# A change to a kernel

A Trainium2 kernel in raw Bass. Each change is traced through the code before it is run; then its result is given, and at the end why.

## The inputs

From the reference program:

~~~python
D_MODEL = 1024
BATCH = 1
SEQ = 256
DEPTH = 1
HEAD_DIM = 64
DSA_HEADS = 16
DSA_KV_DIM = 64
IDX_HEADS = 8
IDX_DIM = 32
DSA_TOPK = 256
NSA_HEADS = 16
NSA_KV_HEADS = 2
NSA_GROUP = NSA_HEADS // NSA_KV_HEADS
CMP_BLOCK = 32
CMP_STRIDE = 16
SEL_BLOCK = 64
SEL_TOPN = 4
WINDOW = 512
SSD_INNER = 2 * D_MODEL
SSD_HEAD_DIM = 64
SSD_HEADS = SSD_INNER // SSD_HEAD_DIM
SSD_GROUPS = 4
SSD_HPG = SSD_HEADS // SSD_GROUPS
SSD_STATE = 128
SSD_CONV_DIM = SSD_INNER + 2 * SSD_GROUPS * SSD_STATE
CONV_WIDTH = 4
SSD_CHUNK = 128
D_FF = 4 * D_MODEL
Q_BLOCK = 128
EPS = 1e-6
NEG = -1e30
IN_SPLITS = (DSA_HEADS * HEAD_DIM, DSA_KV_DIM, DSA_KV_DIM, IDX_HEADS * IDX_DIM, IDX_DIM, IDX_HEADS,
             NSA_HEADS * HEAD_DIM, 6 * NSA_KV_HEADS * HEAD_DIM, 3 * NSA_HEADS,
             SSD_INNER, SSD_CONV_DIM, SSD_HEADS, 3 * D_MODEL)
D_IN = sum(IN_SPLITS)
DEPTH_2 = 2
EPS_RMS = 1e-6
EPS_LN = 1e-5
W_CONV = D_MODEL
CONV_K = 31
W_POOL = D_MODEL
POOL_WINDOWS = (2, 4, 8, 16)
def setup_inputs(seed=0):
    out = dict(first_inputs(seed))
    for name, value in second_inputs(seed + 1).items():
        if name != "x":
            out[name + "_2"] = value
    return out
def setup_inputs(seed=0):
    import zlib
    import numpy as np
    out = dict(_drawn_inputs(seed))
    spreads = {}
    factors = {'dsa_q_norm': 8.0,
     'dsa_k_norm': 8.0,
     'nsa_q_norm': 8.0,
     'nsa_k_norm': 8.0,
     'nsa_cmp_pos': 8.0,
     'ssd_conv_b': 3.809,
     'ssd_d': 6.833,
     'ssd_norm_g': 5.202,
     'norm2_g': 3.207,
     'norm_even_2': 7.798,
     'conv_a_b_2': 61.642,
     'ln_a_g_2': 64.0,
     'ln_a_b_2': 64.0,
     'pool_b_2': 31.372,
     'pool_scale_2': 2.826,
     'norm_odd_2': 39.04,
     'conv_c_b_2': 36.08,
     'b_rg_2': 195.674,
     'b_ig_2': 64.0,
     'final_norm_2': 23.088}
    for name, (base, spread) in spreads.items():
        noise = np.random.default_rng([zlib.crc32(name.encode()), seed]).standard_normal(out[name].shape)
        drawn = base * np.exp(spread * noise) if base else spread * noise
        out[name] = jnp.asarray(drawn.astype(out[name].dtype))
    for name, factor in factors.items():
        out[name] = (out[name] * factor).astype(out[name].dtype)
    return out
~~~

## The kernel

This version passes the check below. Parts that the changes do not touch are left out, as marked.

~~~python
from contextlib import ExitStack
import concourse.bass as bass
from concourse import mybir
F32 = mybir.dt.float32
F32R = mybir.dt.float32r
ALU = mybir.AluOpType
ACT = mybir.ActivationFunctionType
AX = mybir.AxisListType
P = 128
S = 256
NT = S // P
D = 1024
KD = D // P
HD = 64
NEG = -1e30
MARK = -3e38
TOPK = 64
SCALE = HD ** -0.5
N_CMP = 15
SSD_H = 32
FFC = 4 * D // P
LRU_H = 12
CONV_K = 31
WINDOWS = (2, 4, 8, 16)
RING = 5
HIS = 3
AHEAD = 2
TOK = 408
TOK_IW, TOK_NG, TOK_DT, TOK_DV, TOK_VS, TOK_VW = 0, 8, 56, 88, 152, 280
COLUMNS = [("norm1", 8), ("dq_g", 1), ("dk_g", 1), ("nq_g", 1), ("nk_g", 3), ("cmp_pos", 64),
           ("ssd_cw", 96), ("ssd_cb", 24), ("ssd_d", 16), ("ssd_g", 16), ("norm2", 8),
           ("even_g", 8), ("even_cw", 248), ("even_cb", 8), ("ln_g", 8), ("ln_b", 8), ("pool_b", 8),
           ("pool_s", 8), ("odd_g", 8), ("odd_cw", 48), ("odd_cb", 12), ("b_rg", 12), ("b_ig", 12),
           ("lam", 12), ("final_g", 8)]
AT, _n = {}, 0
for _name, _w in COLUMNS:
    AT[_name] = _n
    _n += _w
NCOLS = _n
PHASES = [("iq", 2, 8), ("ik", 1, 8), ("dk", 1, 8), ("kc", 1, 8), ("vc", 1, 8), ("ks", 1, 8), ("kw", 1, 8),
          ("dq", 8, 8), ("nq", 8, 8), ("xbc", 24, 8), ("sz", 16, 8), ("mg", 24, 8),
          ("br_dsa", 8, 8), ("br_nsa", 8, 8), ("br_ssd", 8, 16), ("w_out", 8, 8),
          ("ff1", 32, 8), ("ff2", 8, 32), ("val_glu", 16, 8), ("b_val", 8, 8), ("b_gate", 8, 8),
          ("a_gate", 8, 8), ("pool", 8, 2), ("even_yb", 8, 8), ("even_ya", 8, 8), ("xr", 12, 8), ("gate", 12, 8),
          ("rg_ig", 24, 1), ("odd_out", 8, 12)]
ON_VECTOR = {"br_dsa", "br_nsa", "br_ssd", "w_out", "ff2", "even_yb", "even_ya", "odd_out"}
PLAIN = {"br_dsa", "br_nsa", "b_val", "pool", "rg_ig"}
XT, HH, HL, DQ, NQ, SZ, XB, MGA, MGB, XD = 0, 8, 16, 24, 32, 40, 56, 80, 88, 96
KCP, DK, KC, VC, KS, KW = 40, 44, 45, 46, 47, 48
WTOK, HF0 = 56, 69
WCMP = 80
RL, IDX = 96, 100
IQ, IKZ = 112, 114
XW, HST = 112, 116
HF = 116
FFH, FFL, FFR, FFS = 24, 56, 88, 92
UB, VA, TA, AC, GA, GB, BV, DP, YA, YB, YAL, YBL, SQ = 24, 33, 41, 49, 57, 65, 73, 82, 90, 98, 106, 33, 114
XC, U2, TI, GG, LA, R2, W1, LYH, LYL = 24, 36, 48, 60, 72, 84, 96, 36, 72
ARENA = 124
def schedule():
    out = []
    jobs = {name: [("job", name, i) for i in range(n)] for name, n, _ in PHASES}
    def squared(q, projections):
        for c, job in enumerate(projections):
            out.extend([job, ("nsq", q, c)])
            if c >= 1:
                out.append(("nsum", q, c - 1))
        out.extend([("nsum", q, 7), ("norm", q)])
    out += [("nsq", 0, c) for c in range(8)] + [("nsum", 0, c) for c in range(8)] + [("norm", 0)] + [("split", "h0", c) for c in range(8)] + [("fills",), ("tok", 0), ("tok", 1)]
    for name in ("iq", "ik", "dk", "kc", "vc", "ks", "kw"):
        out += jobs[name]
    out += [("cmp_in",), ("cmp_mm",)]
    out += [("qsq", 0), ("qsq", 1), ("qap", 0), ("qsq", 2), ("qap", 1), ("qsq", 3), ("qap", 2), ("qap", 3)]
    for n, job in enumerate(jobs["dq"] + jobs["nq"]):
        out.append(job)
        if n >= 1:
# ... lines 77 to 106 left out
    at = 0
# ... lines 108 to 135 left out
    pool, a_gate, even_yb = jobs["pool"], jobs["a_gate"], jobs["even_yb"]
    val_glu, b_val = jobs["val_glu"], jobs["b_val"]
# ... lines 138 to 160 left out
    xr, rg_ig = jobs["xr"], jobs["rg_ig"]
# ... lines 162 to 170 left out
    for j in range(12):
        out.append(jobs["gate"][j])
        if j < 3:
            out += [("lru", 6 + 2 * j), ("lru", 7 + 2 * j)]
# ... lines 175 to 180 left out
        if j >= 4:
            out.append(("scanout", j - 4))
    for h in range(9, 12):
        out += [("scan", h), ("scanout", h - 1)]
    out += [("scanout", 11)] + [("split", "ly", c) for c in range(12)]
    squared(4, jobs["odd_out"])
    out.append(("store",))
    at, splits = 0, {}
    order = [s for s in out if s[0] == "job"]
    starts = []
    for s in order:
        starts += [s] * {name: k for name, _, k in PHASES}[s[1]]
    units = len(starts) // 8
    for u in range(units):
        if starts[8 * u][1] not in PLAIN:
            splits.setdefault(("tok", 0) if u < AHEAD else starts[8 * (u - AHEAD)], []).append(("wsplit", u))
    final = []
    for s in out:
        final += splits.get(s, []) + [s]
    out = final
    assert len(set(out)) == len(out)
    return out
def psum_tenants(steps):
    turns = {"proj": [], "score": [], "turn": [], "pv": [], "mean": []}
    where = {}
    def add(group, key, readers):
        where[key] = (group, len(turns[group]))
        turns[group].append(readers)
    for s in steps:
        k = s[0]
        if k == "job":
            add("proj", s, "D" if s[1] in ON_VECTOR else "A")
        elif k in ("tok", "cmp_mm", "idx", "cbt", "st"):
            add("score", s, "A")
        elif k in ("sA", "pA"):
# ... lines 216 to 221 left out
        elif k in ("vcmp", "pT", "sB", "btr"):
# ... lines 223 to 229 left out
        elif k in ("norm", "qsq", "acum", "ynorm"):
# ... lines 231 to 236 left out
def program(nc, x_t, w_stream, w_tok, w_cmp, cols, rows, out):
# ... lines 238 to 241 left out
    at = 0
# ... lines 243 to 257 left out
    with ExitStack() as ctx:
        def sb(name, shape):
            return ctx.enter_context(nc.sbuf_tensor(name, shape, F32))
        def psum(name, shape):
            return ctx.enter_context(nc.psum_tensor(name, shape, F32))
        sems = {}
        def sem(name):
            if name not in sems:
                sems[name] = ctx.enter_context(nc.semaphore(name))
            return sems[name]
        def under(name, shape, back):
            return nc.alloc_sbuf_tensor_at(name, shape, F32R, offset=nc.sbuf_base - back)
        arena = sb("arena", [P, ARENA, S])
        arena_r = [under(f"arena_r{c}", [P, 4, S], (ARENA - c) * S * 4) for c in range(0, ARENA, 4)]
        ring = sb("ring", [P, RING, 8, P])
        ring_lo = under("ring_lo", [P, RING, 8, P], RING * 8 * P * 4)
        ring_hi = ctx.enter_context(nc.sbuf_tensor("ring_hi", [P, HIS, 8, P], F32R))
        par = sb("par", [P, NCOLS])
        row = sb("row", [P, 2 * SSD_H])
        tok = sb("tok", [P, NT, TOK])
        sbuf_s = sb("sbuf_s", [P, 4, 512])
        sbuf_t = sb("sbuf_t", [P, 2, 512])
        raw = sb("raw", [P, 3, 3 + S])
        th = sb("th", [P, 3, S])
        sqb = sb("sqb", [P, 2, S])
        root = sb("root", [P, 2, S])
        rinv = sb("rinv", [P, S])
        kk_d = sb("kk_d", [P, 2, S])
        kk_s = sb("kk_s", [P, 2, 2, S])
        kk_w = sb("kk_w", [P, 2, 2, S])
        kk_c = sb("kk_c", [P, 2, 2, 32])
        kcr = sb("kcr", [P, 2, 2, 32])
        vcl = sb("vcl", [P, 4, P])
        pc = arena[:, RL:RL + 2, :].rearrange("p c s -> p (c s)").rearrange("p (h n) -> p h n", n=32)
        ec = arena[:, RL + 2, :].rearrange("p (h n) -> p h n", n=16)
        rq = sb("rq", [P, 64])
        pct = arena[:, IQ:IQ + 4, :].rearrange("p (t c) s -> p t (c s)", t=NT)
        bmt = kk_d[:, :, :].rearrange("p a s -> p (a s)").rearrange("p (g n) -> p g n", g=4)
        cbt = kk_s[:, :, :, :].rearrange("p t a s -> p t (a s)")
        caus = sb("caus", [P, NT, S])
        jneg = sb("jneg", [P, P])
        dmask = arena[:, IDX + 2:IDX + 4, :]
        ident = sb("ident", [P, P])
        ones = sb("ones", [P, P])
        mean_d = sb("mean_d", [P, P])
        mean_h = sb("mean_h", [P, P])
        upper = sb("upper", [P, P])
        cneg = sb("cneg", [P, NT, 16])
        cvis = sb("cvis", [P, NT, 16])
        icnt = sb("icnt", [P, 4, 16])
        small = sb("small", [P, 64])
        gates = sb("gates", [P, NT, 48])
        sp = sb("sp", [P, 6, 76])
        dta = sb("dta", [P, 64])
        ea = sb("ea", [P, 32])
        ac = sb("ac", [P, 96])
        dec = sb("dec", [P, 32])
        half = sb("half", [P, 160])
        m8 = sb("m8", [P, 8])
        srow = sb("srow", [P, 4, 8])
        crow = row[:, 0:48].rearrange("p (r h) -> p r h", r=3)
        ytmp = pct[:, 0, 0:2 * P].rearrange("p (c i) -> p c i", c=2)
        wtmp = kk_w[:, :, :, :].rearrange("p a b s -> p a (b s)")[:, :, 0:272]
        bank = {"proj": [psum(f"p_proj{i}", [P, 512]) for i in range(3)],
                "score": [psum(f"p_score{i}", [P, 512]) for i in range(2)],
                "turn": [psum("p_turn", [P, 512])]}
        bank["pv"] = [psum("p_pv", [P, 512])]
        bank["mean"] = [psum("p_mean", [P, 512])]
        filled = {g: sem(f"{g}_filled") for g in turns}
        read = {(g, e): sem(f"{g}_read_{'act' if e == 'A' else 'dve'}") for g in turns for e in "AD"}
        w_in = [sem(f"w_in{i}") for i in range(RING)]
        def A(c, n=1):
            return arena[:, c, :] if n == 1 else arena[:, c:c + n, :]
        def R(c):
            return arena_r[c // 4][:, c % 4, :]
        def flat(c, n):
            return arena[:, c:c + n, :].rearrange("p c s -> p (c s)")
        wtok = flat(WTOK, 13)[:, 0:8 * TOK].rearrange("p (k n) -> p k n", k=8)
        wcmp = flat(WCMP, 8).rearrange("p (v m e) -> p v m e", v=2, m=16)
# ... lines 337 to 342 left out
        def col(name, i=0):
            return par[:, AT[name] + i:AT[name] + i + 1]
        def slot(key):
            g, n = where[key]
            return bank[g][n % slots[g]][:, 0:256 if g == "mean" else 512]
        def turn(key):
            return where[key][1]
        def readers_done(eng, key):
            g, n = where[key]
            prev = n - slots[g]
            if prev >= 0:
                for e in turns[g][prev]:
                    eng.wait_ge(read[g, e], sum(e in r for r in turns[g][:prev + 1]))
        def was_read(eng, key, reader="A"):
            g, n = where[key]
            eng.wait_ge(read[g, reader], sum(reader in r for r in turns[g][:n + 1]))
        parts = {"y": (lambda c: A(SZ + c), lambda c: R(XB + c), lambda c: R(XD + c), "yf_ready", "P"),
                 "mix": (lambda c: A(MGA + c), lambda c: R(HH + c), lambda c: R(HL + c), "mixf_ready", "P"),
                 "ff": (lambda c: A(FFS + c % 4), lambda c: R(FFH + c), lambda c: R(FFL + c), "ffs_ready", "D"),
                 "ya": (lambda c: A(SQ + c), lambda c: R(YA + c), lambda c: R(YAL + c), "yaf_ready", "P"),
                 "yb": (lambda c: A(GB + c), lambda c: R(YB + c), lambda c: R(YBL + c), "ybf_ready", "P"),
                 "ly": (lambda c: A(GG + c), lambda c: R(LYH + c), lambda c: R(LYL + c), "lyf_ready", "P")}
        for q in range(4):
            src = HF0 if q == 0 else HF
            parts[f"h{q}"] = (lambda c, src=src: A(src + c), lambda c: R(HH + c), lambda c: R(HL + c),
                              "hf_ready", "P")
        def source_count(tag, c):
            return c + 1 + (8 * int(tag[1]) if tag[0] == "h" else 0)
        split_units = [s[1] for s in steps if s[0] == "wsplit"]
        hi_slot = {u: n % HIS for n, u in enumerate(split_units)}
        hi_before = {u: split_units[n - HIS] if n >= HIS else None for n, u in enumerate(split_units)}
        hi_turn = {u: n + 1 for n, u in enumerate(split_units)}
        unit_of = {}
        for s in order:
            for b in range(first[s], first[s] + blocks[s]):
                unit_of.setdefault(b // 8, s[1])
        def on_gpsimd(u):
            if unit_of[u] in ("val_glu", "b_gate", "a_gate", "even_yb", "xr", "gate"):
                return True
            if unit_of[u] in ("xbc",):
                return hi_turn[u] % 3 > 0
            return hi_turn[u] % 2 == 0
        lo_turn = {}
        for side in (True, False):
            for n, u in enumerate([u for u in split_units if on_gpsimd(u) == side]):
                lo_turn[u] = n + 1
        def remainder(eng, u):
            eng.wait_ge(sem("w_hi_ready"), hi_turn[u])
            return eng.tensor_tensor(ring_lo[:, u % RING, :, :].rearrange("p k n -> p (k n)"),
                                     ring[:, u % RING, :, :].rearrange("p k n -> p (k n)"),
                                     ring_hi[:, hi_slot[u], :, :].rearrange("p k n -> p (k n)").bitcast(F32),
                                     ALU.subtract)
        def part_remainder(eng, tag, c):
            src, hi, lo, _, _ = parts[tag]
            eng.wait_ge(sem(f"hi_{tag}"), c + 1)
            return eng.tensor_tensor(lo(c), src(c), hi(c).bitcast(F32), ALU.subtract)
        qn = [(A(DK), S, 52), (A(KS), S, 54), (A(KW), S, 55),
              (kcr[:, 0, :, :].rearrange("p g n -> p (g n)"), 64, 53)]
        def soft(i):
            if i < 16:
                return i // 8, i % 8, kk_d[:, :, :], DQ, dmask, TOK_DV, None
            u, kind = (i - 16) // 2, (i - 16) % 2
            t, c = u // 8, u % 8
            g = c // 4
            kk = (kk_w if kind else kk_s)[:, g, :, :]
            return t, c, kk, NQ, caus, (TOK_VW if kind else TOK_VS) + 64 * g, kind + 1
        CONSTS, ZEROS = 6 + 4 * 16, 22
        SMALL_ZEROS = 14
        block = ctx.enter_context(nc.Block())
        @block.sync
        def _(sp_eng):
            sp_eng.dma_start(arena[:, XT:XT + 8, :], x_t).then_inc(sem("x_in"), 16)
            sp_eng.dma_start(par[:, :], cols).then_inc(sem("par_in"), 16)
            sp_eng.dma_start(wtok, w_tok).then_inc(sem("wtok_in"), 16)
            for u in range(n_units):
                if u >= RING:
                    sp_eng.wait_ge(filled["proj"], used[u - RING])
                sp_eng.dma_start(ring[:, u % RING, :, :].rearrange("p k n -> p (k n)"),
                                 w_stream[u]).then_inc(w_in[u % RING], 16)
            sp_eng.wait_ge(sem("hf_ready"), 40)
            sp_eng.dma_start(out, arena[:, HF:HF + 8, :]).then_inc(sem("stored"), 16)
            sp_eng.wait_ge(sem("stored"), 16)
        @block.gpsimd
        def _(pool):
            consts = sem("consts")
            counts, last = {}, []
            def note(semaphore):
                n = str(semaphore.name)
                counts[n] = counts.get(n, 0) + 1
                last[:] = [semaphore, counts[n]]
            def settle():
                if last:
                    pool.wait_ge(*last)
            def link(ins):
                ins.then_inc(sem("pool_chain"), 1)
                note(sem("pool_chain"))
                settle()
            n = [0]
            def const(ins):
                ins.then_inc(consts, 1)
                note(consts)
                n[0] += 1
# ... lines 445 to 462 left out
            for s in steps:
# ... lines 464 to 484 left out
                elif k == "uE":
# ... lines 486 to 490 left out
                    if t == 1:
                        e = sbuf_t[:, i % 2, :].rearrange("p (h i) -> p h i", h=4)
                        link(pool.tensor_tensor(e, e, A(XB + 20 + g)[:, P:S].unsqueeze(1).to_broadcast([P, 4, P]),
                                                ALU.mult))
                    if i == 0:
                        was_read(pool, ("cbt", 1))
                    pool.tensor_tensor(
                        l, l, cbt[:, t, P * g:P * g + P].unsqueeze(1).to_broadcast([P, 4, P]),
                        ALU.mult).then_inc(sem("m_ready"), 1); note(sem("m_ready"))
                elif k == "job" and s[1] == "mg":
                    j = s[2]
                    was_read(pool, s)
                    gate = A((MGA if j < 8 else MGB) + j % 8)
                    pool.tensor_scalar(gate, gate, 0.5, 0.5, ALU.mult, ALU.add)\
                        .then_inc(sem("mg_ready"), 1); note(sem("mg_ready"))
                elif k == "wsplit" and on_gpsimd(s[1]):
                    remainder(pool, s[1]).then_inc(sem("w_lo_pool"), 1); note(sem("w_lo_pool"))
                elif k == "split" and parts[s[1]][4] == "P":
                    part_remainder(pool, s[1], s[2]).then_inc(sem(f"lo_{s[1]}"), 1)
                    note(sem(f"lo_{s[1]}"))
                elif k == "pads":
                    was_read(pool, ("job", "ff2", 7), "D")
                    pool.memset(ub[:, :, 0:30], 0.0).then_inc(sem("pads_ready"), 1); note(sem("pads_ready"))
                    pool.memset(bv[:, :, 0:16], 0.0).then_inc(sem("pads_ready"), 1); note(sem("pads_ready"))
                elif k == "winsum":
                    c = s[1]
                    g, w = c // 2, WINDOWS[c // 2]
                    was_read(pool, ("job", "b_val", c))
                    if c == 0:
                        pool.wait_ge(sem("pads_ready"), 2)
                    src, reach, flip = bv[:, c, :], 1, 0
                    while reach < w:
                        dst = wtmp[:, flip, :]
                        lo = 2 * reach - 1
                        link(pool.tensor_tensor(dst[:, lo:272], src[:, lo:272], src[:, lo - reach:272 - reach],
# ... lines 526 to 532 left out
        def _(act):
# ... lines 534 to 536 left out
            def note(semaphore):
                n = str(semaphore.name)
                counts[n] = counts.get(n, 0) + 1
                last[:] = [semaphore, counts[n]]
            def settle():
                if last:
                    act.wait_ge(*last)
            def link(ins):
                ins.then_inc(sem("act_chain"), 1)
                note(sem("act_chain"))
                settle()
            def take(key):
                act.wait_ge(filled[where[key][0]], turn(key) + 1)
                return slot(key)
            act.wait_ge(sem("zeros"), SMALL_ZEROS)
            ths = [0]
            for s in steps:
# ... lines 554 to 557 left out
                elif k == "tok":
                    ps = take(s)
                    act.activation(tok[:, s[1], :], ps[:, 0:TOK], ACT.Copy).then_inc(read["score", "A"], 1); note(read["score", "A"])
                elif k == "softplus":
                    act.wait_ge(read["score", "A"], 2)
# ... lines 563 to 566 left out
                    act.wait_ge(sem("abs_ready"), 1)
                    act.activation(sp[:, 1, :], sp[:, 1, :], ACT.Exp, scale=-1.0).then_inc(sem("expabs_ready"), 1); note(sem("expabs_ready"))
                elif k == "acum":
                    ps = take(s)
                    act.activation(ac[:, :], ps[:, 0:96], ACT.Copy).then_inc(read["mean", "A"], 1); note(read["mean", "A"])
                    act.wait_ge(sem("decarg_ready"), 1)
                    act.activation(dec[:, :], dec[:, :], ACT.Exp).then_inc(sem("dec_ready"), 1); note(sem("dec_ready"))
# ... lines 574 to 613 left out
                elif k == "pT":
                    act.activation(pct[:, s[1], :], take(s), ACT.Copy).then_inc(read["turn", "A"], 1)
                elif k == "sE":
                    i = s[1]
# ... lines 618 to 625 left out
                elif k == "sB":
# ... lines 627 to 629 left out
                    if i >= 2:
                        act.wait_ge(sem("pv_done"), i - 1)
                    act.activation(sbuf_t[:, i % 2, 0:256 * (t + 1)], ps[:, 0:256 * (t + 1)], ACT.Copy)\
                        .then_inc(read["turn", "A"], 1); note(read["turn", "A"])
                elif k == "sC" and s in where:
                    i = s[1]
                    t, c, _, q, _, _, _ = soft(i)
                    act.wait_ge(sem("pv_done"), i + 1)
                    act.activation(A(q + c)[:, P * t:P * t + P], slot(s)[:, 0:P], ACT.Copy)\
                        .then_inc(read["pv", "A"], 1); note(read["pv", "A"])
# ... lines 640 to 649 left out
                elif k == "cbt":
                    ps = take(s)
                    act.activation(cbt[:, s[1], :], ps, ACT.Copy).then_inc(read["score", "A"], 1); note(read["score", "A"])
                elif k == "st":
                    g = s[1]
                    ps = take(s)
                    act.activation(hst[:, 512 * g:512 * g + 512], ps, ACT.Copy).then_inc(read["score", "A"], 1); note(read["score", "A"])
                elif k == "uE":
                    i = s[1]
                    if i >= 8:
                        key = ("uA", i)
                        ps = take(key)
                        was_read(act, key, "D")
                        if i == 8:
                            act.wait_ge(sem("pv_done"), 48)
                        elif i >= 10:
                            act.wait_ge(sem("pv_done"), 48 + i - 1)
                        act.activation(sbuf_t[:, i % 2, :], ps, ACT.Exp).then_inc(read["score", "A"], 1)
                        note(read["score", "A"])
                    act.wait_ge(sem("seg_ready"), i + 1)
                    l = sbuf_s[:, i % 4, :]
                    act.activation(l, l, ACT.Exp).then_inc(sem("l_ready"), 1); note(sem("l_ready"))
                elif k == "wsplit":
                    u = s[1]
                    act.wait_ge(w_in[u % RING], 16 * (u // RING + 1))
                    if hi_before[u] is not None:
                        act.wait_ge(filled["proj"], used[hi_before[u]])
                    act.activation(ring_hi[:, hi_slot[u], :, :].rearrange("p k n -> p (k n)"),
                                   ring[:, u % RING, :, :].rearrange("p k n -> p (k n)"), ACT.Copy)\
                        .then_inc(sem("w_hi_ready"), 1); note(sem("w_hi_ready"))
                elif k == "split":
                    _, tag, c = s
                    src, hi, lo, ready, _ = parts[tag]
                    act.wait_ge(sem(ready), source_count(tag, c))
                    act.activation(hi(c), src(c), ACT.Copy).then_inc(sem(f"hi_{tag}"), 1)
                    note(sem(f"hi_{tag}"))
                elif k == "ynorm":
                    ps = take(s)
                    act.activation(root[:, 0, :], ps, ACT.Sqrt, bias=small[:, 0:1], scale=0.5).then_inc(read["mean", "A"], 1); note(read["mean", "A"])
                elif k == "ln":
                    ps = take(s)
                    act.activation(root[:, 1, :], ps, ACT.Copy).then_inc(read["mean", "A"], 1); note(read["mean", "A"])
                elif k == "lnv":
                    ps = take(s)
                    act.activation(root[:, 0, :], ps, ACT.Sqrt, bias=small[:, 1:2]).then_inc(read["mean", "A"], 1); note(read["mean", "A"])
                elif k == "lnout":
                    c = s[1]
                    act.wait_ge(sem("ln_z"), c + 1)
                    link(act.activation(A(AC + c), A(AC + c), ACT.Identity, bias=half[:, 8 + c:9 + c],
                                        scale=half[:, c:c + 1]))
                    act.activation(A(SQ + c), A(AC + c), ACT.Tanh).then_inc(sem("ln_tanh"), 1); note(sem("ln_tanh"))
                elif k == "lru":
# ... lines 702 to 710 left out
                elif k == "job" and s[1] not in ON_VECTOR:
# ... lines 712 to 715 left out
                    if name == "pool":
                        act.activation(A(HF + j), ps, ACT.Identity, bias=half[:, 56 + j:57 + j],
                                       scale=col("pool_s", j)).then_inc(done, 1); note(done)
                    elif name == "iq":
                        act.activation(A(IQ + j), ps, ACT.Copy).then_inc(done, 1); note(done)
                    elif name == "ik":
                        act.wait_ge(sem("zeros"), ZEROS)
# ... lines 723 to 725 left out
                    elif name in ("dk", "kc", "vc", "ks", "kw"):
                        to = {"dk": DK, "kc": KC, "vc": VC, "ks": KS, "kw": KW}[name]
                        act.activation(A(to), ps, ACT.Copy).then_inc(done, 1); note(done)
                    elif name in ("dq", "nq"):
                        n = j if name == "dq" else 8 + j
# ... lines 731 to 742 left out
                    elif name == "mg":
                        if j >= 16:
                            was_read(act, ("job", "br_nsa", j - 16), "D")
                        act.activation(A((MGA if j < 8 else MGB) + j % 8), ps, ACT.Tanh, scale=0.5).then_inc(done, 1); note(done)
                    elif name == "ff1":
                        if j >= 4:
                            act.wait_ge(sem("ffs_ready"), j - 3)
                        act.activation(A(FFR + j % 4), ps, ACT.Relu).then_inc(done, 1); note(done)
                    elif name == "val_glu":
                        c = j // 2
                        if j % 2 == 0:
                            act.activation(A(VA + c), ps, ACT.Copy, scale=0.5).then_inc(done, 1); note(done)
                        else:
                            act.activation(A(TA + c), ps, ACT.Tanh, scale=0.5).then_inc(done, 1); note(done)
                    elif name == "b_val":
                        if j == 0:
                            act.wait_ge(sem("pads_ready"), 2)
                        act.activation(A(DP + j), ps, ACT.Copy)
                        act.activation(bv[:, j, 16:16 + S], ps, ACT.Copy, scale=1.0 / WINDOWS[j // 2]).then_inc(done, 1); note(done)
                    elif name in ("sz", "a_gate", "b_gate", "gate"):
                        to = {"sz": SZ, "a_gate": GA, "b_gate": GB, "gate": GG}[name]
# ... lines 764 to 770 left out
                        if b >= 3:
                            act.wait_ge(sem("gated"), b - 2)
                        act.activation(th[:, b % 3, :], ps, ACT.Tanh, scale=0.5).then_inc(done, 1); note(done)
                    elif name == "rg_ig":
                        h = j // 2
                        if j % 2 == 0:
                            link(act.activation(A(U2 + h), ps, ACT.Tanh, bias=half[:, 16 + h:17 + h], scale=0.5))
                            act.activation(A(U2 + h), A(U2 + h), ACT.Tanh, bias=half[:, 40 + h:41 + h],
                                           scale=half[:, 40 + h:41 + h]).then_inc(done, 1); note(done)
                        else:
                            act.activation(A(TI + h), ps, ACT.Tanh, bias=half[:, 28 + h:29 + h], scale=0.5)\
                                .then_inc(done, 1); note(done)
        @block.vector
        def _(dve):
            counts, last = {}, []
            def note(semaphore):
                n = str(semaphore.name)
                counts[n] = counts.get(n, 0) + 1
                last[:] = [semaphore, counts[n]]
            def settle():
                if last:
                    dve.wait_ge(*last)
            def link(ins):
                ins.then_inc(sem("dve_chain"), 1)
                note(sem("dve_chain"))
                settle()
            def pair(ins):
                ins.then_inc(sem("dve_chain"), 1)
                note(sem("dve_chain"))
                dve.wait_ge(sem("dve_chain"), counts[str(sem("dve_chain").name)] - 1)
            def take(key):
                dve.wait_ge(filled[where[key][0]], turn(key) + 1)
                return slot(key)
            zeros = [0]
            def fill(ap, value):
                dve.memset(ap, value).then_inc(sem("zeros"), 1)
                note(sem("zeros"))
                zeros[0] += 1
# ... lines 809 to 826 left out
            link(dve.tensor_scalar(half[:, 16:40], par[:, AT["b_rg"]:AT["b_rg"] + 24], 0.5, None, ALU.mult))
            link(dve.tensor_scalar(half[:, 64:160], par[:, AT["ssd_cw"]:AT["ssd_cw"] + 96], 0.5, None, ALU.mult))
            link(dve.tensor_scalar(par[:, AT["ssd_cb"]:AT["ssd_cb"] + 24], par[:, AT["ssd_cb"]:AT["ssd_cb"] + 24],
                                   0.5, None, ALU.mult))
            link(dve.tensor_tensor(half[:, 56:64], par[:, AT["pool_b"]:AT["pool_b"] + 8],
                                   par[:, AT["pool_s"]:AT["pool_s"] + 8], ALU.mult))
            link(dve.tensor_tensor(half[:, 52:53], col("dk_g"), col("dq_g"), ALU.mult))
            link(dve.tensor_scalar(half[:, 53:56], par[:, AT["nk_g"]:AT["nk_g"] + 3], col("nq_g"), None, ALU.mult))
            sq = sem("sq_ready")
            ths = [0]
            for s in steps:
                k = s[0]
                settle()
                if k == "nsq":
                    _, q, c = s
                    h = HF0 if q == 0 else HF
                    if q == 0 and c == 0:
                        dve.wait_ge(sem("x_in"), 16)
                    dve.tensor_tensor(A(h + c), A(XT + c), A(XT + c), ALU.mult).then_inc(sq, 1); note(sq)
                elif k == "norm":
                    q = s[1]
                    h = HF0 if q == 0 else HF
                    was_read(dve, s)
                    link(dve.reciprocal(rinv[:, :], root[:, 0, :]))
                    g = ("norm1", "norm2", "even_g", "odd_g", "final_g")[q]
                    for c in range(8):
                        dve.scalar_tensor_tensor(out=A(h + c), in0=A(XT + c), scalar=col(g, c), in1=rinv[:, :],
                                                 op0=ALU.mult, op1=ALU.mult).then_inc(sem("hf_ready"), 1)
                        note(sem("hf_ready"))
                elif k == "wsplit" and not on_gpsimd(s[1]):
                    remainder(dve, s[1]).then_inc(sem("w_lo_dve"), 1); note(sem("w_lo_dve"))
                elif k == "split" and parts[s[1]][4] == "D":
                    part_remainder(dve, s[1], s[2]).then_inc(sem(f"lo_{s[1]}"), 1)
                    note(sem(f"lo_{s[1]}"))
                elif k == "ffsq":
                    j = s[1]
                    was_read(dve, ("job", "ff1", j))
                    if j >= 4:
                        dve.wait_ge(sem("hi_ff"), j - 3)
                    dve.tensor_tensor(A(FFS + j % 4), A(FFR + j % 4), A(FFR + j % 4), ALU.mult)\
                        .then_inc(sem("ffs_ready"), 1); note(sem("ffs_ready"))
                elif k == "fills":
                    for tile in (kcr, raw, kk_d, kk_s, kk_w, kk_c, vcl):
                        fill(tile[:], 0.0)
                    fill(ikz, 0.0)
                    assert zeros[0] == ZEROS
                elif k == "softplus":
                    dve.wait_ge(sem("zeros"), ZEROS)
                    was_read(dve, ("tok", 1))
                    dve.wait_ge(sem("row_in"), 16)
                    for t in range(NT):
                        dve.tensor_tensor(sp[:, 0, 32 * t:32 * t + 32], tok[:, t, TOK_DT:TOK_DT + 32], row[:, 0:32],
                                          ALU.add)
                    link(dve.tensor_scalar(sp[:, 0, 64:76], par[:, AT["lam"]:AT["lam"] + 12], -1.0, None, ALU.mult))
                    dve.scalar_tensor_tensor(out=sp[:, 1, :], in0=sp[:, 0, :], scalar=-1.0, in1=sp[:, 0, :],
                                             op0=ALU.mult, op1=ALU.max)\
# ... lines 883 to 1066 left out
                elif k == "uA":
# ... lines 1068 to 1071 left out
                    if i >= 4:
                        dve.wait_ge(sem("pv_done"), 48 + i - 3)
                    else:
                        dve.wait_ge(sem("pv_done"), 48)
                    dve.tensor_tensor(x, ps, ac[:, 32 * t + 4 * hq:32 * t + 4 * hq + 4].unsqueeze(2)
                                      .to_broadcast([P, 4, P]), ALU.subtract).then_inc(read["score", "D"], 1); note(read["score", "D"])
# ... lines 1078 to 1080 left out
                elif k == "uB":
                    i = s[1]
                    t, hq = i // 8, i % 8
                    dve.wait_ge(sem("pv_done"), 48 + i + 1)
                    ps = slot(s)
                    if i == 0:
# ... lines 1087 to 1202 left out
        def _(pe):
            pe.wait_ge(sem("zeros"), SMALL_ZEROS)
            for s in steps:
# ... lines 1206 to 1314 left out
                elif k == "sC":
# ... lines 1316 to 1326 left out
                    for h in range(2):
                        for kt in range(t + 1):
                            n = 2 * kt + h
                            mm = pe.matmul(ps[64 * h:64 * h + 64, 0:P], tok[:, kt, v:v + 64],
                                           sbuf_t[:, i % 2, P * n:P * n + P], start=(gate is None and kt == 0),
                                           stop=(kt == t and gate in (None, 2)), skip_group_check=True)
                    mm.then_inc(sem("pv_done"), 1)
                elif k == "xtr":
                    i = s[1]
# ... lines 1336 to 1371 left out
                elif k == "uB":
# ... lines 1373 to 1379 left out
                    for h in range(4):
# ... lines 1381 to 1384 left out
                        if t == 1:
                            mm = pe.matmul(o, hst[:, 64 * head:64 * head + 64], sbuf_t[:, i % 2, P * h:P * h + P],
                                           start=False, stop=True, skip_group_check=True)
                    mm.then_inc(sem("pv_done"), 1)
                elif k == "ynorm":
                    readers_done(pe, s)
# ... lines 1391 to 1404 left out
                elif k == "job":
# ... lines 1406 to 1427 left out
                        rhs = [A(XC + j // 2)]
                    else:
                        rhs = [(parts[tag][1](c), parts[tag][2](c)) for c in range(n)]
                    for c in range(n):
                        b = b0 + c
                        u = b // 8
                        if name in PLAIN:
                            if b % 8 == 0:
                                pe.wait_ge(w_in[u % RING], 16 * (u // RING + 1))
                            mm = pe.matmul(slot(s)[:, 0:S], ring[:, u % RING, b % 8, :], rhs[c],
                                           start=(c == 0), stop=(c == n - 1))
                        else:
                            if j == 0:
                                pe.wait_ge(sem(f"lo_{tag}"), c + 1)
                            if b % 8 == 0:
                                pe.wait_ge(sem("w_lo_pool" if on_gpsimd(u) else "w_lo_dve"), lo_turn[u])
                            w_hi, w_lo = ring_hi[:, hi_slot[u], b % 8, :], ring_lo[:, u % RING, b % 8, :]
                            hi, lo = rhs[c]
                            pe.matmul(slot(s)[:, 0:S], w_hi, hi, start=(c == 0), stop=False)
                            pe.matmul(slot(s)[:, 0:S], w_hi, lo, start=False, stop=False)
                            mm = pe.matmul(slot(s)[:, 0:S], w_lo, hi, start=False, stop=(c == n - 1))
                        if b % 8 == 7 or c == n - 1:
                            mm.then_inc(filled["proj"], 1)
def kernel(**inputs):
    import numpy as np
    import concourse.bacc as bacc
    from concourse.bass_utils import run_bass_kernel_spmd
    a = {k: np.asarray(v) for k, v in inputs.items()}
    w = a["w_in"][0]
    cuts = np.cumsum([0, 1024, 64, 64, 256, 32, 8, 1024, 768, 48, 2048, 3072, 32, 3072])
    (dq, dk, dv, iq, ik, iw, nq, nkv, ng, sz, xbc, dt, mg) = [w[:, cuts[i]:cuts[i + 1]] for i in range(13)]
    kc, vc, ks, vs, kw, vw = [nkv[:, 128 * i:128 * i + 128] for i in range(6)]
    def tiles(m):
        K, N = m.shape
        return m.reshape(K // 128, 128, N // 128, 128).transpose(2, 0, 1, 3)
    even = a["w_in_even_2"][0]
    val, glu, a_gate, b_val, b_gate = [even[:, 1024 * i:1024 * i + 1024] for i in range(5)]
    odd = a["w_in_odd_2"][0]
    weights = {
# ... lines 1467 to 1469 left out
        "br_dsa": tiles(a["w_br_dsa"][0]), "br_nsa": tiles(a["w_br_nsa"][0]), "br_ssd": tiles(a["w_br_ssd"][0]),
        "w_out": tiles(a["w_out"][0]), "ff1": tiles(a["w_ff1"][0]), "ff2": tiles(a["w_ff2"][0]),
        "val_glu": np.stack([tiles(val), tiles(glu)], axis=1).reshape(16, 8, 128, 128),
        "b_val": tiles(b_val), "b_gate": tiles(b_gate), "a_gate": tiles(a_gate),
        "pool": a["pool_w_2"][0].reshape(4, 2, 128, 2, 128).transpose(0, 3, 1, 2, 4).reshape(8, 2, 128, 128),
        "even_ya": tiles(a["w_out_even_2"][0][:D]), "even_yb": tiles(a["w_out_even_2"][0][D:]), "xr": tiles(odd[:, :1536]), "gate": tiles(odd[:, 1536:]),
        "rg_ig": np.stack([a["w_rg_2"][0], a["w_ig_2"][0]], axis=1).reshape(24, 1, 128, 128),
        "odd_out": tiles(a["w_out_odd_2"][0]),
# ... lines 1478 to 1486 left out
    def chunks(v):
        return v.reshape(-1, 128).T
    def twice(v):
        return np.concatenate([v, v]).reshape(128, 1)
# ... lines 1491 to 1512 left out
    aps = [nc.dram_tensor(k, v.shape, mybir.dt.from_np(v.dtype), kind="ExternalInput").ap() for k, v in arrays.items()]
    out = nc.dram_tensor("out_t", (128, 8, 256), F32, kind="ExternalOutput").ap()
# ... lines 1515 to 1519 left out
~~~

## The check

Each version is built for the chip and then run in the instruction-level simulator with its race detector on. The run must end, and the outputs must be finite and agree with the reference within bounds. A version can fail by a data race, a semaphore race, a deadlock, NaN or inf, wrong values, a read of memory that it has not written, or a refusal by the build. The simulator fills memory that was never written with NaN and refuses most reads of bytes that still belong to an earlier tile.

## Change 1, to the kernel above

~~~diff
--- before.py
+++ after.py
@@ -44,6 +44,7 @@
           ("a_gate", 8, 8), ("pool", 8, 2), ("even_yb", 8, 8), ("even_ya", 8, 8), ("xr", 12, 8), ("gate", 12, 8),
           ("rg_ig", 24, 1), ("odd_out", 8, 12)]
 ON_VECTOR = {"br_dsa", "br_nsa", "br_ssd", "w_out", "ff2", "even_yb", "even_ya", "odd_out"}
+ADDED = {"ff1", "ff2", "val_glu", "b_gate", "a_gate", "even_yb", "even_ya", "xr", "gate", "odd_out"}
 PLAIN = {"br_dsa", "br_nsa", "b_val", "pool", "rg_ig"}
 XT, HH, HL, DQ, NQ, SZ, XB, MGA, MGB, XD = 0, 8, 16, 24, 32, 40, 56, 80, 88, 96
 KCP, DK, KC, VC, KS, KW = 40, 44, 45, 46, 47, 48
@@ -193,7 +194,8 @@
     units = len(starts) // 8
     for u in range(units):
         if starts[8 * u][1] not in PLAIN:
-            splits.setdefault(("tok", 0) if u < AHEAD else starts[8 * (u - AHEAD)], []).append(("wsplit", u))
+            ahead = AHEAD + (starts[8 * u][1] in ADDED)
+            splits.setdefault(("tok", 0) if u < ahead else starts[8 * (u - ahead)], []).append(("wsplit", u))
     final = []
     for s in out:
         final += splits.get(s, []) + [s]
@@ -276,7 +278,9 @@
         row = sb("row", [P, 2 * SSD_H])
         tok = sb("tok", [P, NT, TOK])
         sbuf_s = sb("sbuf_s", [P, 4, 512])
+        minus_s = under("minus_s", [P, 2, 8, P], 4 * 512 * 4)
         sbuf_t = sb("sbuf_t", [P, 2, 512])
+        minus_t = under("minus_t", [P, 1, 8, P], 2 * 512 * 4)
         raw = sb("raw", [P, 3, 3 + S])
         th = sb("th", [P, 3, S])
         sqb = sb("sqb", [P, 2, S])
@@ -284,7 +288,9 @@
         rinv = sb("rinv", [P, S])
         kk_d = sb("kk_d", [P, 2, S])
         kk_s = sb("kk_s", [P, 2, 2, S])
+        hi_kk = under("hi_kk", [P, 1, 8, P], 4 * S * 4)
         kk_w = sb("kk_w", [P, 2, 2, S])
+        minus_kk = under("minus_kk", [P, 1, 8, P], 4 * S * 4)
         kk_c = sb("kk_c", [P, 2, 2, 32])
         kcr = sb("kcr", [P, 2, 2, 32])
         vcl = sb("vcl", [P, 4, P])
@@ -317,7 +323,7 @@
         srow = sb("srow", [P, 4, 8])
         crow = row[:, 0:48].rearrange("p (r h) -> p r h", r=3)
         ytmp = pct[:, 0, 0:2 * P].rearrange("p (c i) -> p c i", c=2)
-        wtmp = kk_w[:, :, :, :].rearrange("p a b s -> p a (b s)")[:, :, 0:272]
+        wtmp = tok[:, :, 0:272]
         bank = {"proj": [psum(f"p_proj{i}", [P, 512]) for i in range(3)],
                 "score": [psum(f"p_score{i}", [P, 512]) for i in range(2)],
                 "turn": [psum("p_turn", [P, 512])]}
@@ -369,13 +375,25 @@
         def source_count(tag, c):
             return c + 1 + (8 * int(tag[1]) if tag[0] == "h" else 0)
         split_units = [s[1] for s in steps if s[0] == "wsplit"]
-        hi_slot = {u: n % HIS for n, u in enumerate(split_units)}
-        hi_before = {u: split_units[n - HIS] if n >= HIS else None for n, u in enumerate(split_units)}
         hi_turn = {u: n + 1 for n, u in enumerate(split_units)}
         unit_of = {}
         for s in order:
             for b in range(first[s], first[s] + blocks[s]):
                 unit_of.setdefault(b // 8, s[1])
+        added = {u: n for n, u in enumerate(u for u in split_units if unit_of[u] in ADDED)}
+        hi_slot, hi_before, holds = {}, {}, {}
+        for n, u in enumerate(split_units):
+            hi_slot[u] = added[u] % (HIS + 1) if u in added else n % HIS
+            hi_before[u] = holds.get(hi_slot[u])
+            holds[hi_slot[u]] = u
+        def w_hi_of(u):
+            return hi_kk[:, 0, :, :] if hi_slot[u] == HIS else ring_hi[:, hi_slot[u], :, :]
+        def lo_of(u):
+            if u not in added:
+                return ring_lo[:, u % RING, :, :]
+            at = hi_slot[u]
+            return minus_s[:, at, :, :] if at < 2 else (minus_t if at == 2 else minus_kk)[:, 0, :, :]
+        lo_added = [sem(f"w_lo_added{n}") for n in range(HIS + 1)]
         def on_gpsimd(u):
             if unit_of[u] in ("val_glu", "b_gate", "a_gate", "even_yb", "xr", "gate"):
                 return True
@@ -384,13 +402,13 @@
             return hi_turn[u] % 2 == 0
         lo_turn = {}
         for side in (True, False):
-            for n, u in enumerate([u for u in split_units if on_gpsimd(u) == side]):
+            for n, u in enumerate([u for u in split_units if u not in added and on_gpsimd(u) == side]):
                 lo_turn[u] = n + 1
         def remainder(eng, u):
             eng.wait_ge(sem("w_hi_ready"), hi_turn[u])
             return eng.tensor_tensor(ring_lo[:, u % RING, :, :].rearrange("p k n -> p (k n)"),
                                      ring[:, u % RING, :, :].rearrange("p k n -> p (k n)"),
-                                     ring_hi[:, hi_slot[u], :, :].rearrange("p k n -> p (k n)").bitcast(F32),
+                                     w_hi_of(u).rearrange("p k n -> p (k n)").bitcast(F32),
                                      ALU.subtract)
         def part_remainder(eng, tag, c):
             src, hi, lo, _, _ = parts[tag]
@@ -503,6 +521,12 @@
                     gate = A((MGA if j < 8 else MGB) + j % 8)
                     pool.tensor_scalar(gate, gate, 0.5, 0.5, ALU.mult, ALU.add)\
                         .then_inc(sem("mg_ready"), 1); note(sem("mg_ready"))
+                elif k == "wsplit" and s[1] in added:
+                    u = s[1]
+                    pool.wait_ge(sem("w_hi_ready"), hi_turn[u])
+                    pool.dma_start(lo_of(u).rearrange("p k n -> p (k n)"),
+                                   ring[:, u % RING, :, :].rearrange("p k n -> p (k n)"),
+                                   accum_op=ALU.add).then_inc(lo_added[hi_slot[u]], 16)
                 elif k == "wsplit" and on_gpsimd(s[1]):
                     remainder(pool, s[1]).then_inc(sem("w_lo_pool"), 1); note(sem("w_lo_pool"))
                 elif k == "split" and parts[s[1]][4] == "P":
@@ -674,9 +698,15 @@
                     act.wait_ge(w_in[u % RING], 16 * (u // RING + 1))
                     if hi_before[u] is not None:
                         act.wait_ge(filled["proj"], used[hi_before[u]])
-                    act.activation(ring_hi[:, hi_slot[u], :, :].rearrange("p k n -> p (k n)"),
-                                   ring[:, u % RING, :, :].rearrange("p k n -> p (k n)"), ACT.Copy)\
-                        .then_inc(sem("w_hi_ready"), 1); note(sem("w_hi_ready"))
+                    if u in added and added[u] <= HIS:
+                        act.wait_ge(sem("pv_done"), 48 + 16)
+                    ins = act.activation(w_hi_of(u).rearrange("p k n -> p (k n)"),
+                                         ring[:, u % RING, :, :].rearrange("p k n -> p (k n)"), ACT.Copy)
+                    if u in added:
+                        ins = act.activation(lo_of(u).rearrange("p k n -> p (k n)"),
+                                             ring[:, u % RING, :, :].rearrange("p k n -> p (k n)"), ACT.Copy,
+                                             scale=-1.0)
+                    ins.then_inc(sem("w_hi_ready"), 1); note(sem("w_hi_ready"))
                 elif k == "split":
                     _, tag, c = s
                     src, hi, lo, ready, _ = parts[tag]
@@ -853,7 +883,7 @@
                         dve.scalar_tensor_tensor(out=A(h + c), in0=A(XT + c), scalar=col(g, c), in1=rinv[:, :],
                                                  op0=ALU.mult, op1=ALU.mult).then_inc(sem("hf_ready"), 1)
                         note(sem("hf_ready"))
-                elif k == "wsplit" and not on_gpsimd(s[1]):
+                elif k == "wsplit" and s[1] not in added and not on_gpsimd(s[1]):
                     remainder(dve, s[1]).then_inc(sem("w_lo_dve"), 1); note(sem("w_lo_dve"))
                 elif k == "split" and parts[s[1]][4] == "D":
                     part_remainder(dve, s[1], s[2]).then_inc(sem(f"lo_{s[1]}"), 1)
@@ -1440,8 +1470,11 @@
                             if j == 0:
                                 pe.wait_ge(sem(f"lo_{tag}"), c + 1)
                             if b % 8 == 0:
-                                pe.wait_ge(sem("w_lo_pool" if on_gpsimd(u) else "w_lo_dve"), lo_turn[u])
-                            w_hi, w_lo = ring_hi[:, hi_slot[u], b % 8, :], ring_lo[:, u % RING, b % 8, :]
+                                if u in added:
+                                    pe.wait_ge(lo_added[hi_slot[u]], 16 * (added[u] // (HIS + 1) + 1))
+                                else:
+                                    pe.wait_ge(sem("w_lo_pool" if on_gpsimd(u) else "w_lo_dve"), lo_turn[u])
+                            w_hi, w_lo = w_hi_of(u)[:, b % 8, :], lo_of(u)[:, b % 8, :]
                             hi, lo = rhs[c]
                             pe.matmul(slot(s)[:, 0:S], w_hi, hi, start=(c == 0), stop=False)
                             pe.matmul(slot(s)[:, 0:S], w_hi, lo, start=False, stop=False)
~~~

### Trace

**1. The diff, hunk by hunk.**
- `ADDED`: ten phases, ff1 to odd_out.
- `schedule`: `wsplit` of an added unit moves 3 units ahead instead of 2.
- New F32R aliases: `minus_s`, `minus_t`, `hi_kk`, `minus_kk`.
- `wtmp` moves from `kk_w` to `tok[:, :, 0:272]`.
- `added`, `hi_slot` (mod 4 for added units), `hi_before`, `w_hi_of`, `lo_of`, four semaphores `w_lo_added0..3`.
- `lo_turn` skips added units; `remainder` uses `w_hi_of`.
- GpSimd: accumulating DMA `ring` → `lo_of(u)`, +16 on `lo_added[slot]`.
- ScalarE `wsplit`: wait `pv_done >= 64` for the first four added units; second activation with `scale=-1.0`.
- VectorE skips added units.
- TensorE waits on `lo_added`, reads `w_hi_of`, `lo_of`.

**2. Where the aliases lie.** `under` places a tensor `back` bytes below `nc.sbuf_base`.
- `minus_s`: 2·8·128·4 = 8192 B, back 8192: all of `sbuf_s`.
- `minus_t`: 4096 B, back 4096: all of `sbuf_t`.
- `hi_kk`: 4096 B over `kk_s` (2·2·256·4 = 4096).
- `minus_kk`: 4096 B over `kk_w`.

Each fits exactly and no space is added.

**3. First writer under each new name.** ScalarE writes the whole of `w_hi_of(u)` and `lo_of(u)`, 1024 elements each, before the increment of `w_hi_ready`. The DMA's read-modify-write of `lo_of(u)` follows `pool.wait_ge(w_hi_ready, hi_turn[u])`. TensorE reads after `lo_added`. No alias is read unwritten.

**4. The increment moved to the second activation.** Does it cover the hi copy? The Trainium skill, "PSUM — Partial Sum Buffer", states that the ScalarE queue is strict FIFO and that an engine-attached increment fires on completion. The two activations both read `ring` and write different tensors, so no same-engine read-after-write arises. The chain to TensorE is second activation → `w_hi_ready` → DMA → `lo_added`. The printed `b_val` branch has the same shape, an unsignalled write of `A(DP + j)` ahead of a signalled one. Completion of the first activation rests on the in-order queue.

**5. Legality and value of the DMA.** The Trainium skill, "DMA: Bandwidth & Descriptors", states that accumulate and cast both need the GpSimd queue, and that a float32r destination always casts. The DMA is on `pool`, with F32 source and F32R destination, 128 partitions × 4096 B. Whether cast and accumulate may be combined in one DMA, the Trainium skill does not say; a refusal remains a residual risk.

The value: if the F32R write rounds, `lo` first holds round(−w) = −hi, then −hi + w, the old remainder. If it does not round, hi = w and lo = 0. Both give hi + lo = w. The same page warns that an accumulate is unsafe beside another access of its bytes; step 6 covers that.

**6. Slot reuse and counts.** Blocks per phase before ff1: 16+6·8+64+64+192+128+192+64+64+128+64 = 1024. Every printed phase total is a multiple of 8.

| `added[u]` | slot | TensorE waits |
|---|---|---|
| 0 | 0 | 16 |
| 3 | 3 | 16 |
| 4 | 0 | 32 |
| 17 | 1 | 80 |

Added units number 32+32+16+8+8+8+8+12+12+12 = 148. The last, 147, takes slot 3 and waits 16·37 = 592; slot 3 receives 37 DMAs. The counts agree.

Can two DMAs fill one count? The DMA of n = 4 follows `w_hi_ready`, which follows `act.wait_ge(filled["proj"], used[hi_before[u]])` with `hi_before` = unit n = 0, whose matmuls waited for 16. One DMA is in flight per semaphore. That wait also keeps ScalarE's rewrite of hi and lo behind TensorE's reads and the earlier DMA.

The first three added units take `ring_hi` slots 0–2; `holds` names the last non-added holder of each, so the wait is emitted. `hi_kk` has no earlier holder and rests on step 8.

**7. Can the deeper lookahead deadlock?** ScalarE handles `wsplit u` before job `starts[8(u−3)]`. It waits:
- `w_in`: the load of u needs `used[u−5]`, earlier than u−3.
- `used[u−4]` in steady state: TensorE's job before u−3; its PSUM slots are drained by earlier steps.

In ff2 a job spans four units, so `wsplit` 3, 4, 5, 6 (relative to ff2 job 0 = units 0–3) all precede job 0 on ScalarE. `wsplit 4` waits for `used[0]`, 5 for `used[1]`, 6 for `used[2]`; `filled["proj"]` rises at `b % 8 == 7`, per unit, so TensorE can advance. TensorE in job 0 also waits `lo_ff >= c+1`, fed by ScalarE's `split ff` steps. If those stood after the job-0 position a cycle would form; the old code placed `wsplit` 2–5 there, with 3 waiting for `used[0]`, so unit 0's splits already stand earlier. `used[1]`, `used[2]` were also waited by old 4 and 5. The requirement on ff2 is unchanged. The last ff1 job's drain precedes.

At the transition: the first ff1 unit u0 is split before w_out unit u0−3 and takes slot 0. Non-added split units: iq 2, six singles, dq 8, nq 8, xbc 24, sz 16, mg 24, br_ssd 16, w_out 8 = 112. Their indices 0..111 give slots n % 3. But the order of `split_units` matters: u0 and w_out's last unit u0−1 (ahead 2) share the position `starts[8(u0−3)]`, u0−1 appended first. So n = 111 is u0−1, slot 0. Then u0 takes slot 0, `hi_before[u0]` = u0−1.

ScalarE waits `filled >= used[u0−1]` before job u0−3. TensorE must finish w_out jobs 5, 6, 7 without further ScalarE steps. w_out is in `ON_VECTOR`, so VectorE drains; `wsplit` u0−1 is already issued, and its remainder on VectorE or GpSimd sits at the same position, before u0's step. On GpSimd, `wsplit u0` blocks on `w_hi_ready`, but w_out's `lo_mix` splits were all consumed at `j == 0`. With three proj banks, job 7 needs job 4 drained, job 5 needs job 2. Both are earlier steps. TensorE's `nsum` 3, 4, 5 between the jobs need VectorE's `nsq`; the mean bank is read by ScalarE only at `norm`, after job 7. No cycle forms. u0+1 (slot 1, holder u0−3) and u0+2 (slot 2, holder u0−2) are met already.

**8. Old tenants of the aliased bytes.** `pv_done` reaches 48+16 after the last `uB`. TensorE reads `sbuf_t` in `uB`, after the ScalarE and GpSimd writes of `sbuf_s`, `sbuf_t` and the GpSimd read of `cbt` (`kk_s`) signalled by `m_ready`; the TensorE wait on it is left out. `kk_w` is read by attention, before count 48. The wait of 64 orders all four first writes. `wtmp` has left `kk_w`.

**9. `wtmp` on `tok`.** Shape [P, 2, 272] within 408 columns. `winsum` follows b_val, which follows ff2 on TensorE, far behind `sC` and `softplus`, the printed readers of `tok`. Later steps read only columns ≥ `lo − reach`, written by the step before. Other `tok` readers are left out.

**10. PLAIN units between added ones.** `added` counts only split units, so holders lie at least four units back. The `ring` refill waits `used[u−5]`, which follows the DMA's read through `lo_added`. Schedule lines for these phases are left out.

**11. Weighing.** No certain fault is found. The riskiest new access is the accumulating DMA into `lo_of(u)` over old attention buffers, closed by `pool.wait_ge(w_hi_ready, hi_turn[u])`, `pv_done >= 64` and the `hi_before` wait. Residual risks: a refusal of the cast-accumulate DMA, a cycle in unseen schedule lines. The forecast is a pass.

Verdict before the run: it passes the check (chance of passing: 62 in 100).

### Result

The version passed the check. It also gave the right result on a Trainium2 chip.

## Why change 1 passed

A near version read memory that it had not written, or went out of bounds:

~~~text
RuntimeError: Attempt to read data for sbuf tensor ring_lo_80 (id: 39) accessed memory that's potentially conflicting with
  - ring (line 262, 
~~~

From that version to this one (the hunks that bear on the fault; 2 others are left out):

~~~diff
--- before.py
+++ after.py
@@ -388,7 +389,10 @@
         def w_hi_of(u):
             return hi_kk[:, 0, :, :] if hi_slot[u] == HIS else ring_hi[:, hi_slot[u], :, :]
-        def minus_of(u):
-            return minus_t[:, 0, :, :] if added[u] % 3 == 2 else minus_s[:, added[u] % 3, :, :]
-        lo_added = [sem(f"w_lo_added{n}") for n in range(3)]
+        def lo_of(u):
+            if u not in added:
+                return ring_lo[:, u % RING, :, :]
+            at = hi_slot[u]
+            return minus_s[:, at, :, :] if at < 2 else (minus_t if at == 2 else minus_kk)[:, 0, :, :]
+        lo_added = [sem(f"w_lo_added{n}") for n in range(HIS + 1)]
         def on_gpsimd(u):
             if unit_of[u] in ("val_glu", "b_gate", "a_gate", "even_yb", "xr", "gate"):
@@ -521,7 +525,7 @@
                     u = s[1]
                     pool.wait_ge(sem("w_hi_ready"), hi_turn[u])
-                    pool.dma_start(ring[:, u % RING, :, :].rearrange("p k n -> p (k n)"),
-                                   minus_of(u).rearrange("p k n -> p (k n)").bitcast(F32),
-                                   accum_op=ALU.add).then_inc(lo_added[added[u] % 3], 16)
+                    pool.dma_start(lo_of(u).rearrange("p k n -> p (k n)"),
+                                   ring[:, u % RING, :, :].rearrange("p k n -> p (k n)"),
+                                   accum_op=ALU.add).then_inc(lo_added[hi_slot[u]], 16)
                 elif k == "wsplit" and on_gpsimd(s[1]):
                     remainder(pool, s[1]).then_inc(sem("w_lo_pool"), 1); note(sem("w_lo_pool"))
@@ -695,12 +699,10 @@
                     if hi_before[u] is not None:
                         act.wait_ge(filled["proj"], used[hi_before[u]])
-                    if u in added and added[u] < 3:
+                    if u in added and added[u] <= HIS:
                         act.wait_ge(sem("pv_done"), 48 + 16)
                     ins = act.activation(w_hi_of(u).rearrange("p k n -> p (k n)"),
                                          ring[:, u % RING, :, :].rearrange("p k n -> p (k n)"), ACT.Copy)
                     if u in added:
-                        if added[u] >= 3:
-                            act.wait_ge(lo_added[added[u] % 3], 16 * (added[u] // 3))
-                        ins = act.activation(minus_of(u).rearrange("p k n -> p (k n)"),
+                        ins = act.activation(lo_of(u).rearrange("p k n -> p (k n)"),
                                              ring[:, u % RING, :, :].rearrange("p k n -> p (k n)"), ACT.Copy,
                                              scale=-1.0)
@@ -1470,8 +1472,8 @@
                             if b % 8 == 0:
                                 if u in added:
-                                    pe.wait_ge(lo_added[added[u] % 3], 16 * (added[u] // 3 + 1))
+                                    pe.wait_ge(lo_added[hi_slot[u]], 16 * (added[u] // (HIS + 1) + 1))
                                 else:
                                     pe.wait_ge(sem("w_lo_pool" if on_gpsimd(u) else "w_lo_dve"), lo_turn[u])
-                            w_hi, w_lo = w_hi_of(u)[:, b % 8, :], ring_lo[:, u % RING, b % 8, :]
+                            w_hi, w_lo = w_hi_of(u)[:, b % 8, :], lo_of(u)[:, b % 8, :]
                             hi, lo = rhs[c]
                             pe.matmul(slot(s)[:, 0:S], w_hi, hi, start=(c == 0), stop=False)
~~~

The riskiest place is TensorE's read of `w_lo` for an added unit. The rule comes from the simulator's message, not from a skill page: most reads under one tensor name, a matmul's among them, are refused while the bytes still belong to another tensor laid over them. `ring_lo` lies over `ring`.

In the near version the DMA accumulated into `ring[:, u % RING, :, :]`, while TensorE took `w_lo` from `ring_lo[:, u % RING, b % 8, :]`. `remainder`, the only printed writer of `ring_lo`, is skipped for added units, so the bytes still belonged to `ring`. The message names that pair of tensors but no instruction; the only printed reader of `ring_lo` is `pe.matmul(slot(s)[:, 0:S], w_lo, hi, ...)`, and the first added unit is the first that `remainder` skips.

Here `lo_of(u)` gives one name to all three accesses. ScalarE writes all 1024 elements with `scale=-1.0`. GpSimd's `dma_start(lo_of(u)..., ring..., accum_op=ALU.add)` follows `w_hi_ready`. TensorE reads after `lo_added[hi_slot[u]]`. Split units that are not added still read `ring_lo`, protected as in the original kernel: `remainder` writes it under that name first.

Reuse is held by `act.wait_ge(filled["proj"], used[hi_before[u]])`, since lo now shares the hi slot, so each semaphore has one DMA in flight. No chip run of the near version is shown.

The trace in hindsight. Step 3 decided it: `lo_of(u)` is written by ScalarE and the DMA under the name that TensorE reads, which is what the near version lacked. One sentence is too wide: step 10's holders "at least four units back" holds among added units, while step 7 itself finds the holder of the first added unit at u0−1.

The result settles step 5's doubt: the accumulating DMA into F32R builds and gave the right result on the chip. It also settles the feared cycle: the run ended.

The unit counts of steps 6 and 7 (148, 112) and step 7's placing of `split ff`, `nsum` and the w_out jobs rested on left-out schedule lines; `used` is not printed. Steps 8 and 9 rested on left-out TensorE waits and `tok` readers. Step 4 took completion order from FIFO issue, which the cited page does not state for ScalarE.

To carry over. When a change replaces the writer of a buffer that has an aliased tensor over the same bytes, check that the last write before each read is made under the name that the reader uses. An accumulating DMA also reads its destination, under the destination's name, so the buffer must first be written under that name, as ScalarE does here.
